# A change to a kernel

A Trainium2 kernel in raw Bass for eight cores. Each change is traced through the code before it is run; then its result is given, and at the end why.

## The inputs

From the reference program:

~~~python
D_MODEL = 1024
BATCH = 8
SEQ = 2048
DEPTH = 4
HEAD_DIM = 64
CONV_WIDTH = 3 * D_MODEL // 8
POOL_WIDTH = D_MODEL // 4
SGU_WIDTH = D_MODEL - CONV_WIDTH - POOL_WIDTH
CONV_HEADS = CONV_WIDTH // HEAD_DIM
SGU_HEADS = SGU_WIDTH // HEAD_DIM
POOL_WINDOWS = (2, 4, 8, 16)
POOL_GROUPS = len(POOL_WINDOWS)
POOL_GROUP_DIM = POOL_WIDTH // POOL_GROUPS
CONV_K = 3
CHUNK = 128
MIX_WIDTH = CONV_WIDTH + POOL_WIDTH + SGU_WIDTH
IN_WIDTH = 3 * CONV_WIDTH + POOL_WIDTH + 2 * SGU_WIDTH
D_FF = -(-8 * D_MODEL // (3 * 256)) * 256
ALPHA = float((2 * DEPTH) ** 0.25)
BETA = float((8 * DEPTH) ** -0.25)
LN_EPS = 1e-5
kernel_name = "hybrid_conv_pool_sgu_deepnorm"
def setup_inputs(seed: int = 0) -> dict:
    key = jax.random.key(seed)
    ks = jax.random.split(key, 16)
    f32 = jnp.float32
    nrm = lambda k, shape: jax.random.normal(k, shape, dtype=f32)
    x = nrm(ks[0], (BATCH, SEQ, D_MODEL))
    w_in = nrm(ks[1], (DEPTH, D_MODEL, IN_WIDTH)) * D_MODEL ** -0.5
    w_conv = nrm(ks[2], (DEPTH, CONV_K, CONV_WIDTH)) * CONV_K ** -0.5
    w_pool = nrm(ks[3], (DEPTH, POOL_GROUPS, POOL_GROUP_DIM, POOL_GROUP_DIM)) * POOL_GROUP_DIM ** -0.5
    pool_scale = 1.0 + 0.1 * nrm(ks[4], (DEPTH, POOL_WIDTH))
    sgu_ln_g = 1.0 + 0.1 * nrm(ks[5], (DEPTH, SGU_WIDTH))
    w_spatial = nrm(ks[6], (DEPTH, SGU_HEADS, CHUNK, CHUNK)) * CHUNK ** -0.5
    b_spatial = 1.0 + 0.1 * nrm(ks[7], (DEPTH, SGU_HEADS, CHUNK))
    w_o = nrm(ks[8], (DEPTH, MIX_WIDTH, D_MODEL)) * (MIX_WIDTH ** -0.5) * BETA
    ln1_g = 1.0 + 0.1 * nrm(ks[9], (DEPTH, D_MODEL))
    ln1_b = 0.02 * nrm(ks[10], (DEPTH, D_MODEL))
    w_gate_up = nrm(ks[11], (DEPTH, D_MODEL, 2 * D_FF)) * D_MODEL ** -0.5
    w_down = nrm(ks[12], (DEPTH, D_FF, D_MODEL)) * (D_FF ** -0.5) * BETA
    ln2_g = 1.0 + 0.1 * nrm(ks[13], (DEPTH, D_MODEL))
    ln2_b = 0.02 * nrm(ks[14], (DEPTH, D_MODEL))
    return {"x": x, "w_in": w_in, "w_conv": w_conv, "w_pool": w_pool,
            "pool_scale": pool_scale, "sgu_ln_g": sgu_ln_g, "w_spatial": w_spatial,
            "b_spatial": b_spatial, "w_o": w_o, "ln1_g": ln1_g, "ln1_b": ln1_b,
            "w_gate_up": w_gate_up, "w_down": w_down, "ln2_g": ln2_g, "ln2_b": ln2_b}
~~~

## The kernel

This version passes the check below. Parts that the changes do not touch are left out, as marked.

~~~python
import numpy as np
import concourse.bass as bass
import concourse.mybir as mybir
from concourse.bass_utils import run_bass_kernel_spmd
from contextlib import ExitStack
F32 = mybir.dt.float32
BF16 = mybir.dt.bfloat16
AF = mybir.ActivationFunctionType
ALU = mybir.AluOpType
AX = mybir.AxisListType.X
DEPTH = 4
D = 1024
SEQ = 2048
NT = 16
NG = 4
C0 = 384
PW = 256
SW = 384
DFF = 2816
NFF = DFF // 128
ALPHA = float((2 * DEPTH) ** 0.25)
EPS = 1e-5
POOL_WINDOWS = (2, 4, 8, 16)
SLABS = ((0, 12), (12, 10))
SLOTS = 8
LOADS = 77
CHUNKS = (("p", 0), ("p", 1), ("xa", 0), ("gc", 0), ("gb", 0), ("xa", 1), ("gc", 1), ("gb", 1),
          ("xa", 2), ("gc", 2), ("gb", 2), ("u", 0), ("u", 1), ("u", 2))
CHUNK_AT = {c: (q // 2, q % 2) for q, c in enumerate(CHUNKS)}
CHUNK_COL = {"xa": 0, "gb": C0, "gc": 2 * C0, "p": 3 * C0, "u": 3 * C0 + PW}
V_COL = 3 * C0 + PW + SW
# ... lines 32 to 45 left out
def vtile(l, i):
    return 16 * l + i
def pair(l, n, c):
    return 2 * (4 * l + n) + c
def triple(l, n, j):
    return 3 * (4 * l + n) + j
def unit(l, n, u):
    return 5 * (4 * l + n) + u
def otile(l, i, nh):
    return 96 * l + 2 * i + nh
def dtile(l, h, s, i, nh):
    return 96 * l + 32 + 16 * (2 * h + s) + 2 * i + nh
def norm(l, w, i):
    return 32 * l + 16 * w + i
def group(l, h, m):
    return 22 * (2 * l + h) + m
def gload(h, m):
    return 11 + 33 * h + m + (6 if m >= 12 else 0)
def dload(h, s, q):
    return 11 + 33 * h + (12, 28)[s] + q
def build_program():
    nc = bass.Bass("TRN2", target_bir_lowering=False, dynamic_dma_scratch_size=4096)
    dr = lambda name, shape, dt=F32, kind="ExternalInput": nc.dram_tensor(name, shape, dt, kind=kind)
# ... lines 69 to 87 left out
    with ExitStack() as es:
        sb = lambda n, s, d=F32: es.enter_context(nc.sbuf_tensor(n, s, d))
        sem = lambda n: es.enter_context(nc.semaphore(n))
        X = sb("X", [128, NT, D])
        XT = sb("XT", [128, 8, SEQ], BF16)
        BIG = sb("BIG", [128, 8 * SEQ], BF16)
        W = [sb(f"W{r}", [128, 2048], BF16) for r in range(SLOTS)]
        VW = sb("VW", [128, 3, 1536], BF16)
        GBUF = sb("GBUF", [128, D])
        BBUF = sb("BBUF", [128, D])
        ident_b = sb("ident_b", [128, 128], BF16)
        maskT = sb("maskT", [128, 128])
        WMT = sb("WMT", [128, 6, 128], BF16)
        BT = sb("BT", [128, 3, 128])
        GSG = [sb(f"GSG{p}", [128, 3]) for p in range(2)]
        WC = [sb(f"WC{p}", [128, 3, 3]) for p in range(2)]
        PSC = [sb(f"PSC{p}", [128, 2]) for p in range(2)]
        WPBD = [sb(f"WPBD{p}", [128, 2, 128], BF16) for p in range(2)]
        PINV = sb("PINV", [128, 2, 16])
        PINVW = sb("PINVW", [128, 2])
        FLAG = sb("FLAG", [128, 1])
        CNH = sb("CNH", [128, 8])
        CEPS = sb("CEPS", [128, 8])
        HALO = sb("HALO", [128, 5, 16])
        VN = [sb(f"VN{p}", [128, SW], BF16) for p in range(5)]
        XB = [sb(f"XB{p}", [128, D], BF16) for p in range(2)]
        SQ = sb("SQ", [128, D], BF16)
        VR = sb("VR", [128, 4 * SW])
        TR = sb("TR", [128, 6 * 528])
        ER = sb("ER", [128, 3 * 512])
        SM = [sb(f"SM{p}", [128, 8, 6]) for p in range(6)]
        MV = sb("MV", [128, 32, 6])
        PS = [es.enter_context(nc.psum_tensor(f"P{b}", [128, 512], F32)) for b in range(8)]
        VB = [VR[:, SW * p:SW * (p + 1)] for p in range(4)]
        TB = [TR[:, 528 * p:528 * (p + 1)] for p in range(6)]
        EB = [ER[:, 512 * p:512 * (p + 1)] for p in range(3)]
        MIX = BIG[:].rearrange("p (k t) -> p k t", t=SEQ)
        ACT_ = BIG[:, 0:12 * 1024].rearrange("p (k t) -> p k t", t=1024)
        SPARE = [BIG[:, 12 * 1024 + 1024 * q:12 * 1024 + 1024 * (q + 1)].bitcast(F32) for q in range(4)]
        FU = [VR[:, 0:512], VR[:, 512:1024]]
        FV = [VR[:, 1024:1536], EB[0]]
        FW = [EB[1], EB[2]]
        FG = [SPARE[0], SPARE[1]]
        BX = TR[:, 0:3072].bitcast(BF16).rearrange("p (j k t) -> p j k t", j=3, t=512)
        d_x = [sem(f"d_x{i}") for i in range(NT)]
        d_id, d_const, d_par, d_wsp, d_gb, d_wp, d_out = (sem(n) for n in ("d_id", "d_const", "d_par", "d_wsp", "d_gb", "d_wp", "d_out"))
        d_w = [sem(f"d_w{r}") for r in range(SLOTS)]
        d_v = [sem(f"d_v{r}") for r in range(2)]
        d_xt = [sem(f"d_xt{r}") for r in range(2)]
        m_v, m_p, m_po, m_xa, m_gc, m_gb, m_u, m_sg, m_out, m_tr, m_fu, m_fv, m_fx, m_fy, m_fv2, m_fx2, m_fu2 = (
            sem(n) for n in ("m_v", "m_p", "m_po", "m_xa", "m_gc", "m_gb", "m_u", "m_sg", "m_out", "m_tr",
                             "m_fu", "m_fv", "m_fx", "m_fy", "m_fv2", "m_fx2", "m_fu2"))
        a_vg, a_vq, a_p, a_po, a_xa, a_tb, a_u, a_sq, a_cast, a_xt, a_fu, a_fv, a_fw, a_g1, a_g2 = (
            sem(n) for n in ("a_vg", "a_vq", "a_p", "a_po", "a_xa", "a_tb", "a_u", "a_sq", "a_cast", "a_xt", "a_fu", "a_fv", "a_fw", "a_g1", "a_g2"))
        (v_id, v_cast0, v_sum, v_mean, v_m2, v_var, v_vn, v_pch, v_pd, v_z, v_y, v_conv, v_sga, v_sg, v_wmt, v_res, v_nm, v_ve, v_gam, v_beta,
         v_wsum, v_bsum, v_c21, v_c12, v_c11, v_t22, v_wread, v_bread) = (
            sem(n) for n in ("v_id", "v_cast0", "v_sum", "v_mean", "v_m2", "v_var", "v_vn", "v_pch", "v_pd", "v_z", "v_y", "v_conv", "v_sga", "v_sg",
                             "v_wmt", "v_res", "v_nm", "v_ve", "v_gam", "v_beta", "v_wsum", "v_bsum", "v_c21", "v_c12", "v_c11", "v_t22", "v_wread", "v_bread"))
        g_init, g_veps, g_vpow, g_vsub, g_halo, g_keep, g_padd, g_lpow, g_c22, g_o1, g_o2 = (
            sem(n) for n in ("g_init", "g_veps", "g_vpow", "g_vsub", "g_halo", "g_keep", "g_padd", "g_lpow", "g_c22", "g_o1", "g_o2"))
        where = {}
        def slot(l, pos):
            return (LOADS * l + pos) % SLOTS
        def loaded(l, pos):
            return 16 * ((LOADS * l + pos) // SLOTS + 1)
        def used_up(k):
            l, pos = divmod(k, LOADS)
            if pos < 7:
                c, j = CHUNKS[2 * pos + 1]
                if c == "p":
                    return m_p, pair(l, 3, j) + 1
                return {"xa": m_xa, "gc": m_gc, "gb": m_gb, "u": m_u}[c], triple(l, 3, j) + 1
            if pos < 11:
                return m_out, otile(l, 15, 1) + 1
            h, p = divmod(pos - 11, 33)
            if p < 12:
                return m_fu2, group(l, h, p) + 1
            if p < 18:
                return m_out, dtile(l, h, 0, 7, 1) + 1
            if p < 28:
                return m_fu2, group(l, h, p - 6) + 1
            return m_out, dtile(l, h, 1, 7, 1) + 1
        def tset(l, n, u):
            s = 3 * (unit(l, n, u) % 2)
            return TB[s], TB[s + 1], TB[s + 2]
        def set_free(l, n, u):
            k = unit(l, n, u) - 2
            if k < 0:
                return None
            g, q = divmod(k, 5)
            return (m_po, 2 * g + q + 1) if q < 2 else (v_conv, 3 * g + q - 2 + 1)
        v3 = lambda h: h.rearrange("p (h d) -> p h d", d=64)
        def tensor_program(e):
            freed = []
            def bank(key, done, value):
                k = len(freed)
                if k >= 8:
                    e.wait_ge(*freed[k - 8])
                freed.append((done, value))
                where[key] = k % 8
                return PS[k % 8]
            def transposes(q):
                e.wait_ge(v_cast0, q + 1)
                o = bank(("t", q), a_xt, q + 1)[:].bitcast(BF16).rearrange("p (k t) -> p k t", t=128)
                for k in range(8):
                    r = e.transpose(o[:, k, :], XB[q % 2][:, k * 128:(k + 1) * 128], ident_b[:])
                r.then_inc(m_tr, 1)
# ... lines 195 to 207 left out
            def chunk(l, n, c, j, signal, done, value):
                pos, half = CHUNK_AT[(c, j)]
                if n == 0 and half == 0:
                    e.wait_ge(d_w[slot(l, pos)], loaded(l, pos))
                o = bank((c, l, n, j), done, value)
                w = W[slot(l, pos)][:].rearrange("p (h kc n) -> p h kc n", h=2, n=128)
                for k in range(8):
                    r = e.matmul(o[:], lhsT=w[:, half, k, :], rhs=XT[:, k, n * 512:(n + 1) * 512], start=(k == 0), stop=(k == 7))
                r.then_inc(signal, 1)
            def pool_out(l, n, c):
                if n == 0 and c == 0:
                    e.wait_ge(d_wp, 64 * (l + 1))
                e.wait_ge(v_pd, pair(l, n, c) + 1)
                z, ta, tb = tset(l, n, c)
                o = bank(("po", l, n, c), a_po, pair(l, n, c) + 1)
                e.matmul(o[:], lhsT=WPBD[l % 2][:, c, :], rhs=ta.bitcast(BF16)[:, 0:512], start=True, stop=True).then_inc(m_po, 1)
            def spatial(l, n, j):
                if j == 0:
                    e.wait_ge(v_vn, vtile(l, 4 * n + 3) + 1)
                    if n == 0:
                        e.wait_ge(v_wmt, 2 * (l + 1))
                o = bank(("sg", l, n, j), v_sg, triple(l, n, j) + 1)
                for t in range(4):
                    vn = VN[vtile(l, 4 * n + t) % 5]
                    for h in range(2):
                        r = e.matmul(o[64 * h:64 * h + 64, t * 128:(t + 1) * 128], lhsT=vn[:, (2 * j + h) * 64:(2 * j + h + 1) * 64], rhs=WMT[:, 2 * j + h, :],
                                     start=True, stop=True)
                r.then_inc(m_sg, 1)
            def out_tile(l, i, nh):
# ... lines 237 to 244 left out
                k0 = otile(l, i, nh)
                o = bank(("o", k0), v_res, k0 + 1)
                for k in range(8):
                    w = W[slot(l, 7 + k // 2)][:].rearrange("p (kc n) -> p kc n", n=D)
                    r = e.matmul(o[:], lhsT=MIX[:, k, i * 128:(i + 1) * 128], rhs=w[:, k % 2, nh * 512:(nh + 1) * 512], start=(k == 0), stop=(k == 7))
                r.then_inc(m_out, 1)
            def gate_up(l, h, m):
                g = group(l, h, m)
                c0 = 1024 * h
                w = W[slot(l, gload(h, m))][:].rearrange("p (b k n) -> p b k n", b=4, n=128)
                s = VW[:, g % 3, :].rearrange("p (b k n) -> p b k n", b=3, n=128)
                e.wait_ge(v_wsum, g + 1)
                if m == 0:
                    e.wait_ge(v_bsum, 2 * (2 * l + h) + 2)
                def product(o, lhs, rhs, first, signal):
                    for k in range(4):
                        r = e.matmul(o[:], lhsT=lhs[:, k, :], rhs=rhs(k), start=(first and k == 0), stop=(k == 3), skip_group_check=not first)
                    r.then_inc(signal, 1)
                ou = bank(("fu", g), v_t22, g + 1)
                product(ou, s[:, 1], lambda k: XT[:, k, c0:c0 + 512], True, m_fu)
                ov = bank(("fv", g), a_fw, g + 1)
                product(ov, s[:, 2], lambda k: XT[:, 4 + k, c0 + 512:c0 + 1024], True, m_fv)
                ox = bank(("fx", g), a_g1, g + 1)
                product(ox, w[:, 3], lambda k: XT[:, 4 + k, c0:c0 + 512], True, m_fx)
                oy = bank(("fy", g), v_c12, g + 1)
                product(oy, w[:, 0], lambda k: XT[:, k, c0 + 512:c0 + 1024], True, m_fy)
                e.wait_ge(a_fv, g + 1)
                product(ov, s[:, 0], lambda k: BX[:, 0, k, :], False, m_fv2)
                e.wait_ge(v_c21, g + 1)
                product(ox, w[:, 1], lambda k: BX[:, 2, k, :], False, m_fx2)
                e.wait_ge(a_fu, g + 1)
                product(ou, w[:, 2], lambda k: BX[:, 1, k, :], False, m_fu2)
            def down(l, h, s):
                m0, nk = SLABS[s]
                for q in range(nk // 2):
                    e.wait_ge(d_w[slot(l, dload(h, s, q))], loaded(l, dload(h, s, q)))
                ws = [W[slot(l, dload(h, s, q))][:].rearrange("p (kc n) -> p kc n", n=D) for q in range(nk // 2)]
                def products(o, i, nh, ks):
                    for k in ks:
                        r = e.matmul(o[:], lhsT=ACT_[:, k, i * 128:(i + 1) * 128], rhs=ws[k // 2][:, k % 2, nh * 512:(nh + 1) * 512], start=(k == 0), stop=(k == nk - 1))
                    return r
                e.wait_ge(g_o2, group(l, h, m0 + nk - 2) + 1)
                first = [bank(("o", dtile(l, h, s, 0, nh)), v_res, dtile(l, h, s, 0, nh) + 1) for nh in range(2)]
                for nh in range(2):
                    products(first[nh], 0, nh, range(nk - 1))
                e.wait_ge(g_o1, group(l, h, m0 + nk - 1) + 1)
                e.wait_ge(g_o2, group(l, h, m0 + nk - 1) + 1)
                for nh in range(2):
                    products(first[nh], 0, nh, (nk - 1,)).then_inc(m_out, 1)
                for i in range(1, 8):
                    for nh in range(2):
                        o = bank(("o", dtile(l, h, s, i, nh)), v_res, dtile(l, h, s, i, nh) + 1)
                        products(o, i, nh, range(nk)).then_inc(m_out, 1)
            e.wait_ge(v_id, 1)
            for q in range(4):
                transposes(q)
            for l in range(DEPTH):
                for n in range(NG):
                    first = l == 0 and n < NG - 1
                    for t in range(4):
                        value_tile(l, 4 * n + t)
                    if l > 0:
                        e.wait_ge(d_xt[0], 16 * (norm(l - 1, 1, 4 * n + 2) // 2 + 1))
                    chunk(l, n, "p", 0, m_p, a_p, pair(l, n, 0) + 1)
# ... lines 309 to 325 left out
                for h in range(2):
                    for s, (m0, nm) in enumerate(SLABS):
                        for m in range(m0, m0 + nm):
                            gate_up(l, h, m)
                        down(l, h, s)
        def scalar_program(e):
            def evict(q):
                e.wait_ge(m_tr, q + 1)
                p = PS[where[("t", q)]][:].bitcast(BF16).rearrange("p (k t) -> p k t", t=128)
                e.activation(out=XT[:, :, q * 128:(q + 1) * 128], in_=p, func=AF.Copy).then_inc(a_xt, 1)
            def value_gelu(l, i):
                k = vtile(l, i)
                e.wait_ge(m_v, k + 1)
                if k >= 4:
                    e.wait_ge(v_vn, k - 4 + 1)
                p = PS[where[("v", k)]]
                e.activation(out=VB[k % 4], in_=p[:, 0:SW], func=AF.Gelu).then_inc(a_vg, 1)
                e.wait_ge(a_vg, k + 1)
                e.activation(out=p[:, 0:SW], in_=VB[k % 4], func=AF.Square).then_inc(a_vq, 1)
            def pool_in(l, n, c):
                e.wait_ge(m_p, pair(l, n, c) + 1)
                e.wait_ge(g_halo, unit(l, n, c) + 1)
                z, ta, tb = tset(l, n, c)
                e.activation(out=z[:, 16:528], in_=PS[where[("p", l, n, c)]][:], func=AF.Copy).then_inc(a_p, 1)
            def pool_out(l, n, c):
                e.wait_ge(m_po, pair(l, n, c) + 1)
                e.activation(out=MIX[:, 3 + c, n * 512:(n + 1) * 512], in_=PS[where[("po", l, n, c)]][:], func=AF.Identity,
                             scale=PSC[l % 2][:, c:c + 1]).then_inc(a_po, 1)
            def conv_xa(l, n, j):
                e.wait_ge(m_xa, triple(l, n, j) + 1)
                e.wait_ge(g_halo, unit(l, n, 2 + j) + 1)
                z, ta, tb = tset(l, n, 2 + j)
                e.activation(out=ta[:, 0:512], in_=PS[where[("xa", l, n, j)]][:], func=AF.Copy).then_inc(a_xa, 1)
            def conv_tap(l, n, j):
                e.wait_ge(v_z, triple(l, n, j) + 1)
                z, ta, tb = tset(l, n, 2 + j)
                e.activation(out=tb[:, 0:512], in_=z[:, 16:528], func=AF.Copy, scale=WC[l % 2][:, j, 2:3]).then_inc(a_tb, 1)
            def gate_gelu(l, n, j):
                k = triple(l, n, j)
                e.wait_ge(m_u, k + 1)
                if k >= 3:
                    e.wait_ge(v_sg, k - 3 + 1)
                e.activation(out=EB[j], in_=PS[where[("u", l, n, j)]][:], func=AF.Gelu).then_inc(a_u, 1)
            def squares(l, w, i):
                k = norm(l, w, i)
                e.wait_ge(v_nm, k + 1)
                e.activation(out=SQ[:], in_=X[:, i, :], func=AF.Square, bias=MV[:, k % 32, 2:3], accum_out=MV[:, k % 32, 3:4]).then_inc(a_sq, 1)
            def cast(l, w, i):
                k = norm(l, w, i)
                if l == DEPTH - 1 and w == 1:
                    return
                e.wait_ge(v_beta, k + 1)
                if k >= 2:
                    e.wait_ge(d_xt[k % 2], 16 * (k // 2))
                else:
                    e.wait_ge(m_tr, 16)
                e.activation(out=XB[k % 2][:], in_=X[:, i, :], func=AF.Copy).then_inc(a_cast, 1)
            def copy_u(g):
                e.wait_ge(m_fu, g + 1)
                if g >= 2:
                    e.wait_ge(g_o1, g - 2 + 1)
                e.activation(out=FU[g % 2], in_=PS[where[("fu", g)]][:], func=AF.Copy).then_inc(a_fu, 1)
            def copy_v(g):
                e.wait_ge(m_fv, g + 1)
                if g >= 2:
                    e.wait_ge(g_o2, g - 2 + 1)
                e.activation(out=FV[g % 2], in_=PS[where[("fv", g)]][:], func=AF.Copy).then_inc(a_fv, 1)
            def copy_w(g):
                e.wait_ge(m_fv2, g + 1)
                e.activation(out=FW[g % 2], in_=PS[where[("fv", g)]][:], func=AF.Copy).then_inc(a_fw, 1)
            def silu_1(g):
                e.wait_ge(v_c11, g + 1)
                e.activation(out=FG[g % 2], in_=PS[where[("fx", g)]][:], func=AF.Silu).then_inc(a_g1, 1)
            def silu_2(g):
                e.wait_ge(g_c22, g + 1)
                e.activation(out=FV[g % 2], in_=FV[g % 2], func=AF.Silu).then_inc(a_g2, 1)
            for q in range(4):
                evict(q)
            for l in range(DEPTH):
                e.wait_ge(d_par, 144 * (l + 1))
                for n in range(NG):
                    first = l == 0 and n < NG - 1
                    for t in range(4):
                        if n == 0 and l > 0 and t < 3:
                            cast(l - 1, 1, 13 + t)
                        value_gelu(l, 4 * n + t)
                    pool_in(l, n, 0)
                    pool_in(l, n, 1)
                    if first:
                        evict(4 * n + 4)
                    for j in range(3):
# ... lines 417 to 428 left out
                for h in range(2):
                    for s, (m0, nm) in enumerate(SLABS):
                        for m in range(m0, m0 + nm):
                            g = group(l, h, m)
                            copy_u(g)
                            copy_v(g)
                            if m > m0:
                                silu_2(g - 1)
                            copy_w(g)
# ... lines 438 to 447 left out
        def vector_program(e):
            chain = [0]
            def value_stats(l, i):
# ... lines 451 to 453 left out
                e.tensor_reduce(out=r(0), in_=v3(VB[k % 4]), axis=AX, op=ALU.add).then_inc(v_sum, 1)
                e.tensor_reduce(out=r(1), in_=v3(PS[where[("v", k)]][:, 0:SW]), axis=AX, op=ALU.add).then_inc(v_sum, 1)
                e.wait_ge(v_sum, 2 * k + 1)
                e.tensor_scalar(out=r(2), in0=r(0), scalar1=1.0 / 64, scalar2=None, op0=ALU.mult).then_inc(v_mean, 1)
                e.wait_ge(v_mean, k + 1)
                e.tensor_tensor(out=r(3), in0=r(2), in1=r(2), op=ALU.mult).then_inc(v_m2, 1)
                e.wait_ge(v_m2, k + 1)
                e.wait_ge(v_sum, 2 * k + 2)
                e.scalar_tensor_tensor(out=r(4), in0=r(1), scalar=1.0 / 64, in1=r(3), op0=ALU.mult, op1=ALU.subtract).then_inc(v_var, 1)
            def value_norm(l, i):
                k = vtile(l, i)
                e.wait_ge(g_vsub, k + 1)
                e.wait_ge(g_vpow, k + 1)
                if k >= 5:
                    e.wait_ge(m_sg, 3 * ((k - 5) // 4) + 3)
                e.tensor_tensor(out=v3(VN[k % 5][:]), in0=v3(VB[k % 4]), in1=SM[k % 6][:, 6, :].unsqueeze(2).to_broadcast([128, 6, 64]), op=ALU.mult).then_inc(v_vn, 1)
            def follow(inst):
                chain[0] += 1
                inst.then_inc(v_pch, 1)
            def pooling(l, n, c):
                z, ta, tb = tset(l, n, c)
                e.wait_ge(g_padd, pair(l, n, c) + 1)
                sh, st = (2, 3) if c == 0 else (8, 15)
                if c == 1:
# ... lines 478 to 490 left out
            def conv_z(l, n, j):
                k = triple(l, n, j)
                z, ta, tb = tset(l, n, 2 + j)
                e.wait_ge(m_gc, k + 1)
                e.wait_ge(a_xa, k + 1)
                e.tensor_tensor(out=z[:, 16:528], in0=PS[where[("gc", l, n, j)]][:], in1=ta[:, 0:512], op=ALU.mult).then_inc(v_z, 1)
            def conv_taps(l, n, j):
                k = triple(l, n, j)
                z, ta, tb = tset(l, n, 2 + j)
                e.wait_ge(a_tb, k + 1)
                e.scalar_tensor_tensor(out=tb[:, 0:512], in0=z[:, 15:527], scalar=WC[l % 2][:, j, 1:2], in1=tb[:, 0:512], op0=ALU.mult, op1=ALU.add).then_inc(v_y, 1)
                e.wait_ge(v_y, 2 * k + 1)
                e.scalar_tensor_tensor(out=tb[:, 0:512], in0=z[:, 14:526], scalar=WC[l % 2][:, j, 0:1], in1=tb[:, 0:512], op0=ALU.mult, op1=ALU.add).then_inc(v_y, 1)
            def conv_out(l, n, j):
                k = triple(l, n, j)
                z, ta, tb = tset(l, n, 2 + j)
                e.wait_ge(m_gb, k + 1)
                e.wait_ge(v_y, 2 * k + 2)
                e.tensor_tensor(out=MIX[:, j, n * 512:(n + 1) * 512], in0=PS[where[("gb", l, n, j)]][:], in1=tb[:, 0:512], op=ALU.mult).then_inc(v_conv, 1)
            def spatial_bias(l, n, j):
                k = triple(l, n, j)
                m = PS[where[("sg", l, n, j)]][:].rearrange("p (a t) -> p a t", t=128)
                e.wait_ge(m_sg, k + 1)
                e.scalar_tensor_tensor(out=m, in0=m, scalar=GSG[l % 2][:, j:j + 1], in1=BT[:, j, :].unsqueeze(1).to_broadcast([128, 4, 128]),
                                       op0=ALU.mult, op1=ALU.add).then_inc(v_sga, 1)
            def spatial_gate(l, n, j):
                k = triple(l, n, j)
                e.wait_ge(v_sga, k + 1)
                e.wait_ge(a_u, k + 1)
                e.tensor_tensor(out=MIX[:, 5 + j, n * 512:(n + 1) * 512], in0=PS[where[("sg", l, n, j)]][:], in1=EB[j], op=ALU.mult).then_inc(v_sg, 1)
            def spatial_weights(l):
                e.wait_ge(d_wsp, 32 * (l + 1))
                if l > 0:
                    e.wait_ge(m_sg, triple(l - 1, 3, 2) + 1)
                for k in range(2):
                    e.tensor_tensor(out=WMT[:, 3 * k:3 * k + 3, :], in0=SPARE[2 + k][:, 0:384].rearrange("p (h t) -> p h t", t=128),
                                    in1=maskT[:].unsqueeze(1).to_broadcast([128, 3, 128]), op=ALU.mult).then_inc(v_wmt, 1)
            def residual(k, i, nh, alpha, kn):
                xs = X[:, i, nh * 512:(nh + 1) * 512]
                e.wait_ge(m_out, k + 1)
                e.scalar_tensor_tensor(out=xs, in0=xs, scalar=alpha, in1=PS[where[("o", k)]][:], op0=ALU.mult, op1=ALU.add,
                                       accum_out=None if kn is None else MV[:, kn % 32, nh:nh + 1]).then_inc(v_res, 1)
            def mean(l, w, i):
                k = norm(l, w, i)
                last = otile(l, i, 1) if w == 0 else dtile(l, i // 8, 1, i % 8, 1)
                e.wait_ge(v_res, last + 1)
                mv = MV[:, k % 32, :]
                e.tensor_scalar(out=mv[:, 2:3], in0=mv[:, 0:1], scalar1=mv[:, 1:2], scalar2=-1.0 / D, op0=ALU.add, op1=ALU.mult).then_inc(v_nm, 1)
            def variance(l, w, i):
                k = norm(l, w, i)
                mv = MV[:, k % 32, :]
                e.wait_ge(a_sq, k + 1)
                e.tensor_scalar(out=mv[:, 4:5], in0=mv[:, 3:4], scalar1=1.0 / D, scalar2=EPS, op0=ALU.mult, op1=ALU.add).then_inc(v_ve, 1)
            def gamma(l, w, i):
                k = norm(l, w, i)
                if i == 0:
                    e.wait_ge(d_gb, 32 * (2 * l + w + 1))
                e.wait_ge(a_sq, k + 1)
                e.scalar_tensor_tensor(out=X[:, i, :], in0=X[:, i, :], scalar=MV[:, k % 32, 2:3], in1=GBUF[:], op0=ALU.add, op1=ALU.mult).then_inc(v_gam, 1)
            def beta(l, w, i):
                k = norm(l, w, i)
                e.wait_ge(v_gam, k + 1)
                e.wait_ge(g_lpow, k + 1)
                e.scalar_tensor_tensor(out=X[:, i, :], in0=X[:, i, :], scalar=MV[:, k % 32, 5:6], in1=BBUF[:], op0=ALU.mult, op1=ALU.add).then_inc(v_beta, 1)
            def token_sums(l, h, c):
                at = 1024 * h + 256 * c
# ... lines 557 to 559 left out
                if l + h > 0:
                    e.wait_ge(m_fu2, group(l, h, 0))
                cols = slice(256 * c, 256 * c + 256)
                n1 = XT[:, :, at:at + 256].rearrange("p (b k) t -> p b k t", b=2)
                n2 = XT[:, :, at + 512:at + 768].rearrange("p (b k) t -> p b k t", b=2)
                e.scalar_tensor_tensor(out=BX[:, 0, :, cols], in0=n1[:, 0], scalar=-1.0, in1=n2[:, 1], op0=ALU.mult, op1=ALU.subtract).then_inc(v_bread, 1)
                e.tensor_tensor(out=BX[:, 1:3, :, cols], in0=n1, in1=n2, op=ALU.add).then_inc(v_bread, 1)
                e.wait_ge(v_bread, 2 * (2 * (2 * l + h) + c) + 2)
                b12_b21 = [[8 * SEQ, 128], [4 * SEQ - 512, 2], [SEQ, 4], [1, 256]]
                b22_b11 = [[8 * SEQ, 128], [-4 * SEQ - 512, 2], [SEQ, 4], [1, 256]]
                e.tensor_tensor(out=bass.AP(XT, at + 512, b12_b21), in0=bass.AP(XT, at + 512, b12_b21), in1=bass.AP(XT, 4 * SEQ + at + 512, b22_b11),
                                op=ALU.subtract).then_inc(v_bsum, 1)
            def weight_sums_1(l, h, m):
                g = group(l, h, m)
                pos = gload(h, m)
                w = W[slot(l, pos)]
                e.wait_ge(d_w[slot(l, pos)], loaded(l, pos))
                if g >= 3:
                    e.wait_ge(m_fu2, g - 3 + 1)
                b = w[:].rearrange("p (b n) -> p b n", n=512)
                s = VW[:, g % 3, :].rearrange("p (b n) -> p b n", n=512)
                e.tensor_tensor(out=s[:, 0:2, :], in0=bass.AP(w, 0, [[2048, 128], [1024, 2], [1, 512]]), in1=b[:, 3, :].unsqueeze(1).to_broadcast([128, 2, 512]), op=ALU.add).then_inc(v_wread, 1)
                e.tensor_tensor(out=s[:, 2, :], in0=b[:, 0, :], in1=b[:, 1, :], op=ALU.add).then_inc(v_wread, 1)
            def weight_sums_2(l, h, m):
                e.wait_ge(v_wread, 2 * group(l, h, m) + 2)
                w = W[slot(l, gload(h, m))]
                e.tensor_tensor(out=bass.AP(w, 512, [[2048, 128], [512, 2], [1, 512]]), in0=bass.AP(w, 512, [[2048, 128], [-512, 2], [1, 512]]),
                                in1=bass.AP(w, 1536, [[2048, 128], [-512, 2], [1, 512]]), op=ALU.subtract).then_inc(v_wsum, 1)
            def sum_21(g):
                e.wait_ge(m_fx, g + 1)
                e.wait_ge(a_fu, g + 1)
                e.tensor_tensor(out=FU[g % 2], in0=PS[where[("fx", g)]][:], in1=FU[g % 2], op=ALU.add).then_inc(v_c21, 1)
            def sum_12(g):
                e.wait_ge(m_fy, g + 1)
                e.wait_ge(a_fv, g + 1)
                e.tensor_tensor(out=FV[g % 2], in0=PS[where[("fy", g)]][:], in1=FV[g % 2], op=ALU.add).then_inc(v_c12, 1)
            def sum_11(g):
                e.wait_ge(m_fx2, g + 1)
                e.wait_ge(a_fw, g + 1)
                e.tensor_tensor(out=PS[where[("fx", g)]][:], in0=PS[where[("fx", g)]][:], in1=FW[g % 2], op=ALU.subtract).then_inc(v_c11, 1)
            def part_22(g):
                e.wait_ge(m_fu2, g + 1)
                e.wait_ge(v_c11, g + 1)
                e.tensor_tensor(out=FW[g % 2], in0=FW[g % 2], in1=PS[where[("fu", g)]][:], op=ALU.add).then_inc(v_t22, 1)
            def cast_in(i):
                e.wait_ge(d_x[i], 16)
                if i >= 2:
                    e.wait_ge(m_tr, i - 2 + 1)
                e.tensor_copy(out=XB[i % 2][:], in_=X[:, i, :]).then_inc(v_cast0, 1)
            e.wait_ge(d_id, 16)
            e.tensor_copy(out=ident_b[:], in_=VB[0][:, 0:128]).then_inc(v_id, 1)
            for i in range(4):
                cast_in(i)
            e.wait_ge(d_const, 64)
            spatial_weights(0)
            for l in range(DEPTH):
                e.wait_ge(d_par, 144 * (l + 1))
                for n in range(NG):
                    first = l == 0 and n < NG - 1
                    for t in range(4):
                        if n == 0 and l > 0 and t < 2:
                            if t == 0:
                                variance(l - 1, 1, 15)
# ... lines 623 to 659 left out
                        variance(l, 0, i - 1)
                    if i < NT:
                        mean(l, 0, i)
                    if 1 <= i < 9:
                        gamma(l, 0, i - 1)
                    if 2 <= i < 10:
                        beta(l, 0, i - 2)
                    if i in (11, 12):
                        weight_sums_1(l, 0, i - 11)
                        weight_sums_2(l, 0, i - 11)
                    if i in (13, 14):
                        token_sums(l, 0, i - 13)
                for h in range(2):
                    for s, (m0, nm) in enumerate(SLABS):
                        for m in range(m0, m0 + nm):
                            g = group(l, h, m)
                            sum_21(g)
                            sum_12(g)
                            if m + 2 < m0 + nm:
                                weight_sums_1(l, h, m + 2)
                                weight_sums_2(l, h, m + 2)
                            sum_11(g)
                            part_22(g)
                        if h == 0 and s == 0 and l + 1 < DEPTH:
                            spatial_weights(l + 1)
                        for i in range(8):
                            t = 8 * h + i
                            if s == 0:
                                gamma(l, h, i + (0 if h else 8))
                                residual(dtile(l, h, 0, i, 0), t, 0, ALPHA, None)
                                beta(l, h, i + (0 if h else 8))
                                residual(dtile(l, h, 0, i, 1), t, 1, ALPHA, None)
                            else:
                                residual(dtile(l, h, 1, i, 0), t, 0, 1.0, norm(l, 1, t))
                                residual(dtile(l, h, 1, i, 1), t, 1, 1.0, norm(l, 1, t))
                                if i >= 1:
                                    variance(l, 1, t - 1)
                                mean(l, 1, t)
                                if h == 0 and i in (3, 4):
                                    token_sums(l, 1, i - 3)
                                if h == 1 and i >= 1:
                                    gamma(l, 1, t - 1)
# ... lines 702 to 716 left out
        def gpsimd_program(e):
# ... lines 718 to 733 left out
            def value_weights(l):
                if l > 0:
                    e.wait_ge(m_fu2, group(l - 1, 1, 21) + 1)
                for q in range(2):
                    e.dma_start(out=VW[:, q, :], in_=w_v_d[l, q]).then_inc(d_v[q], 16)
            def pool_weights(l):
                for c in range(2):
                    for h in range(2):
                        e.dma_start(out=WPBD[l % 2][h * 64:(h + 1) * 64, c, h * 64:(h + 1) * 64], in_=w_pool_d[l, 2 * c + h]).then_inc(d_wp, 16)
            def value_sub(l, i):
                k = vtile(l, i)
                e.wait_ge(v_mean, k + 1)
                e.tensor_tensor(out=v3(VB[k % 4]), in0=v3(VB[k % 4]), in1=SM[k % 6][:, 2, :].unsqueeze(2).to_broadcast([128, 6, 64]),
                                op=ALU.subtract).then_inc(g_vsub, 1)
            def value_rstd(l, i):
                k = vtile(l, i)
                r = lambda q: SM[k % 6][:, q, :]
                e.wait_ge(v_var, k + 1)
                e.tensor_tensor(out=r(5), in0=r(4), in1=CEPS[:, 0:6], op=ALU.add).then_inc(g_veps, 1)
                e.wait_ge(g_veps, k + 1)
                e.tensor_tensor(out=r(6), in0=r(5), in1=CNH[:, 0:6], op=ALU.pow).then_inc(g_vpow, 1)
            def halo(l, n, u):
                z, ta, tb = tset(l, n, u)
                free = set_free(l, n, u)
                if free is not None:
                    e.wait_ge(*free)
                if n == 0 and u == 0 and l > 0:
                    e.wait_ge(m_fu2, group(l - 1, 1, 21) + 1)
                if n == 0:
                    e.memset(z[:, 0:16], 0.0).then_inc(g_halo, 1)
                else:
                    e.wait_ge(g_keep, (3 * l + n - 1) * 5 + u + 1)
                    e.tensor_copy(out=z[:, 0:16], in_=HALO[:, u, :]).then_inc(g_halo, 1)
            def keep(l, n, u):
                if n < NG - 1:
                    z, ta, tb = tset(l, n, u)
                    if u < 2:
                        e.wait_ge(a_p, pair(l, n, u) + 1)
                    else:
                        e.wait_ge(v_z, triple(l, n, u - 2) + 1)
                    e.tensor_copy(out=HALO[:, u, :], in_=z[:, 512:528]).then_inc(g_keep, 1)
            def pool_add(l, n, c):
                z, ta, tb = tset(l, n, c)
                e.wait_ge(a_p, pair(l, n, c) + 1)
                e.wait_ge(g_halo, unit(l, n, c) + 1)
                e.tensor_tensor(out=ta[:, 1:528], in0=z[:, 1:528], in1=z[:, 0:527], op=ALU.add).then_inc(g_padd, 1)
            def rstd(l, w, i):
                k = norm(l, w, i)
                e.wait_ge(v_ve, k + 1)
                e.tensor_tensor(out=MV[:, k % 32, 5:6], in0=MV[:, k % 32, 4:5], in1=CNH[:, 0:1], op=ALU.pow).then_inc(g_lpow, 1)
            def gated(l, h, m):
                g = group(l, h, m)
                ml = m - 12 if m >= 12 else m
                e.wait_ge(v_t22, g + 1)
                e.wait_ge(v_c12, g + 1)
                e.tensor_tensor(out=FW[g % 2], in0=FV[g % 2], in1=FW[g % 2], op=ALU.subtract).then_inc(g_c22, 1)
                e.wait_ge(a_g1, g + 1)
                e.wait_ge(v_c21, g + 1)
                e.tensor_tensor(out=ACT_[:, ml, 0:512], in0=FG[g % 2], in1=FU[g % 2], op=ALU.mult).then_inc(g_o1, 1)
                e.wait_ge(a_g2, g + 1)
                e.wait_ge(g_c22, g + 1)
                e.tensor_tensor(out=ACT_[:, ml, 512:1024], in0=FV[g % 2], in1=FW[g % 2], op=ALU.mult).then_inc(g_o2, 1)
            e.memset(CEPS[:], EPS).then_inc(g_init, 1)
            e.memset(CNH[:], -0.5).then_inc(g_init, 1)
            for p in range(2):
                e.memset(WPBD[p][:], 0.0).then_inc(g_init, 1)
            value_weights(0)
            loads_to(8)
            e.wait_ge(g_init, 4)
            pool_weights(0)
            for l in range(DEPTH):
                base = LOADS * l
                for n in range(NG):
                    for t in range(4):
                        if n == 0 and l > 0 and t == 0:
                            rstd(l - 1, 1, 15)
                        value_sub(l, 4 * n + t)
# ... lines 811 to 851 left out
        def sync_program(e):
            def norm_params(l, w):
                for buf, name in ((GBUF, f"ln{w + 1}_g"), (BBUF, f"ln{w + 1}_b")):
                    e.dma_start(out=buf[:], in_=bass.AP(ln_h[name], l * D, [[0, 128], [1, D]])).then_inc(d_gb, 16)
            def mixer_params(l):
                p = l % 2
                for k in range(2):
                    e.dma_start(out=SPARE[2 + k][:, 0:384].rearrange("p (h t) -> p h t", t=128), in_=w_spT_d[l][:, 3 * k:3 * k + 3, :]).then_inc(d_wsp, 16)
                for j in range(3):
                    for h in range(2):
                        e.dma_start(out=BT[64 * h:64 * h + 64, j, :], in_=bass.AP(b_sp_h, l * 768 + (2 * j + h) * 128, [[0, 64], [1, 128]])).then_inc(d_par, 16)
                e.dma_start(out=GSG[p][:], in_=sgu_gT_d[l]).then_inc(d_par, 16)
                e.dma_start(out=WC[p][:], in_=w_convT_d[l]).then_inc(d_par, 16)
                e.dma_start(out=PSC[p][:], in_=pscale_d[l]).then_inc(d_par, 16)
            def transpose(l, w, i):
                k = norm(l, w, i)
                e.wait_ge(a_cast, k + 1)
                if w == 1:
                    e.wait_ge(m_fu2, group(l, i // 8, 21) + 1)
                else:
                    e.wait_ge(m_u, triple(l, 3, 2) + 1)
                e.dma_start_transpose(out=XT[:, :, i * 128:(i + 1) * 128], in_=XB[k % 2][:]).then_inc(d_xt[k % 2], 16)
# ... lines 874 to 883 left out
            for l in range(DEPTH):
                for i in range(NT):
                    transpose(l, 0, i)
                    if i == 7 and l + 1 < DEPTH:
                        e.wait_ge(m_out, otile(l, 15, 1) + 1)
                        mixer_params(l + 1)
                e.wait_ge(v_beta, norm(l, 0, 15) + 1)
                norm_params(l, 1)
                if l + 1 < DEPTH:
# ... lines 893 to 895 left out
            for i in range(NT):
                e.wait_ge(v_beta, norm(DEPTH - 1, 1, i) + 1)
                e.dma_start(out=out_d[i * 128:(i + 1) * 128, :], in_=X[:, i, :]).then_inc(d_out, 16)
            e.wait_ge(d_out, 16 * NT)
# ... lines 900 to 932 left out
_NC_CACHE = {}
def kernel(**inputs):
    key = "full"
    if key not in _NC_CACHE:
        _NC_CACHE[key] = build_program()
    nc = _NC_CACHE[key]
    in_maps = [_host_inputs(inputs, b) for b in range(8)]
    res = run_bass_kernel_spmd(nc, in_maps, core_ids=list(range(8)))
    out = np.stack([np.asarray(r["out"], dtype=np.float32) for r in res.results], axis=0)
    return out
~~~

## The check

Each version is built for the chip and then run in the instruction-level simulator with its race detector on. The run must end, and the outputs must be finite and agree with the reference within bounds. A version can fail by a data race, a semaphore race, a deadlock, NaN or inf, wrong values, a read of memory that it has not written, or a refusal by the build. The simulator fills memory that was never written with NaN and refuses most reads of bytes that still belong to an earlier tile. The race detector takes semaphore waits and drains, with what follows from them, as order. Queue order serves between TensorE's matmuls and transposes, except in the row-tile case below; on another engine it does not order a compute instruction's write after an earlier compute instruction's read, whatever the distance. It also counts as data races, when nothing orders them, two engines on one PSUM bank and 32-partition quadrant, reads included; two matmuls from different row tiles of one tiling mode into one bank and quadrant; and two Pool instructions in which different Q7 cores both read or both write the same 16 partitions, the cores being counted from each operand's start partition. A wait on an engine's compute instruction covers its earlier compute instructions. Most reads of SBUF or PSUM bytes last written under another tensor's name are refused, padding included.

## Change 1, to the kernel above

~~~diff
--- before.py
+++ after.py
@@ -127,7 +127,6 @@
         FU = [VR[:, 0:512], VR[:, 512:1024]]
         FV = [VR[:, 1024:1536], EB[0]]
         FW = [EB[1], EB[2]]
-        FG = [SPARE[0], SPARE[1]]
         BX = TR[:, 0:3072].bitcast(BF16).rearrange("p (j k t) -> p j k t", j=3, t=512)
         d_x = [sem(f"d_x{i}") for i in range(NT)]
         d_id, d_const, d_par, d_wsp, d_gb, d_wp, d_out = (sem(n) for n in ("d_id", "d_const", "d_par", "d_wsp", "d_gb", "d_wp", "d_out"))
@@ -140,11 +139,11 @@
         a_vg, a_vq, a_p, a_po, a_xa, a_tb, a_u, a_sq, a_cast, a_xt, a_fu, a_fv, a_fw, a_g1, a_g2 = (
             sem(n) for n in ("a_vg", "a_vq", "a_p", "a_po", "a_xa", "a_tb", "a_u", "a_sq", "a_cast", "a_xt", "a_fu", "a_fv", "a_fw", "a_g1", "a_g2"))
         (v_id, v_cast0, v_sum, v_mean, v_m2, v_var, v_vn, v_pch, v_pd, v_z, v_y, v_conv, v_sga, v_sg, v_wmt, v_res, v_nm, v_ve, v_gam, v_beta,
-         v_wsum, v_bsum, v_c21, v_c12, v_c11, v_t22, v_wread, v_bread) = (
+         v_wsum, v_bsum, v_c21, v_c12, v_c11, v_t22, v_wread, v_bread, v_o1) = (
             sem(n) for n in ("v_id", "v_cast0", "v_sum", "v_mean", "v_m2", "v_var", "v_vn", "v_pch", "v_pd", "v_z", "v_y", "v_conv", "v_sga", "v_sg",
-                             "v_wmt", "v_res", "v_nm", "v_ve", "v_gam", "v_beta", "v_wsum", "v_bsum", "v_c21", "v_c12", "v_c11", "v_t22", "v_wread", "v_bread"))
-        g_init, g_veps, g_vpow, g_vsub, g_halo, g_keep, g_padd, g_lpow, g_c22, g_o1, g_o2 = (
-            sem(n) for n in ("g_init", "g_veps", "g_vpow", "g_vsub", "g_halo", "g_keep", "g_padd", "g_lpow", "g_c22", "g_o1", "g_o2"))
+                             "v_wmt", "v_res", "v_nm", "v_ve", "v_gam", "v_beta", "v_wsum", "v_bsum", "v_c21", "v_c12", "v_c11", "v_t22", "v_wread", "v_bread", "v_o1"))
+        g_init, g_veps, g_vpow, g_vsub, g_halo, g_keep, g_padd, g_lpow, g_c22, g_o2 = (
+            sem(n) for n in ("g_init", "g_veps", "g_vpow", "g_vsub", "g_halo", "g_keep", "g_padd", "g_lpow", "g_c22", "g_o2"))
         where = {}
         def slot(l, pos):
             return (LOADS * l + pos) % SLOTS
@@ -264,7 +263,7 @@
                 product(ou, s[:, 1], lambda k: XT[:, k, c0:c0 + 512], True, m_fu)
                 ov = bank(("fv", g), a_fw, g + 1)
                 product(ov, s[:, 2], lambda k: XT[:, 4 + k, c0 + 512:c0 + 1024], True, m_fv)
-                ox = bank(("fx", g), a_g1, g + 1)
+                ox = bank(("fx", g), v_o1, g + 1)
                 product(ox, w[:, 3], lambda k: XT[:, 4 + k, c0:c0 + 512], True, m_fx)
                 oy = bank(("fy", g), v_c12, g + 1)
                 product(oy, w[:, 0], lambda k: XT[:, k, c0 + 512:c0 + 1024], True, m_fy)
@@ -287,7 +286,7 @@
                 first = [bank(("o", dtile(l, h, s, 0, nh)), v_res, dtile(l, h, s, 0, nh) + 1) for nh in range(2)]
                 for nh in range(2):
                     products(first[nh], 0, nh, range(nk - 1))
-                e.wait_ge(g_o1, group(l, h, m0 + nk - 1) + 1)
+                e.wait_ge(v_o1, group(l, h, m0 + nk - 1) + 1)
                 e.wait_ge(g_o2, group(l, h, m0 + nk - 1) + 1)
                 for nh in range(2):
                     products(first[nh], 0, nh, (nk - 1,)).then_inc(m_out, 1)
@@ -383,7 +382,7 @@
             def copy_u(g):
                 e.wait_ge(m_fu, g + 1)
                 if g >= 2:
-                    e.wait_ge(g_o1, g - 2 + 1)
+                    e.wait_ge(v_o1, g - 2 + 1)
                 e.activation(out=FU[g % 2], in_=PS[where[("fu", g)]][:], func=AF.Copy).then_inc(a_fu, 1)
             def copy_v(g):
                 e.wait_ge(m_fv, g + 1)
@@ -395,7 +394,7 @@
                 e.activation(out=FW[g % 2], in_=PS[where[("fv", g)]][:], func=AF.Copy).then_inc(a_fw, 1)
             def silu_1(g):
                 e.wait_ge(v_c11, g + 1)
-                e.activation(out=FG[g % 2], in_=PS[where[("fx", g)]][:], func=AF.Silu).then_inc(a_g1, 1)
+                e.activation(out=PS[where[("fx", g)]][:], in_=PS[where[("fx", g)]][:], func=AF.Silu).then_inc(a_g1, 1)
             def silu_2(g):
                 e.wait_ge(g_c22, g + 1)
                 e.activation(out=FV[g % 2], in_=FV[g % 2], func=AF.Silu).then_inc(a_g2, 1)
@@ -601,6 +600,10 @@
                 e.wait_ge(m_fu2, g + 1)
                 e.wait_ge(v_c11, g + 1)
                 e.tensor_tensor(out=FW[g % 2], in0=FW[g % 2], in1=PS[where[("fu", g)]][:], op=ALU.add).then_inc(v_t22, 1)
+            def product_1(l, h, m):
+                g = group(l, h, m)
+                e.wait_ge(a_g1, g + 1)
+                e.tensor_tensor(out=ACT_[:, m - 12 if m >= 12 else m, 0:512], in0=PS[where[("fx", g)]][:], in1=FU[g % 2], op=ALU.mult).then_inc(v_o1, 1)
             def cast_in(i):
                 e.wait_ge(d_x[i], 16)
                 if i >= 2:
@@ -675,11 +678,14 @@
                             g = group(l, h, m)
                             sum_21(g)
                             sum_12(g)
+                            if m > m0:
+                                product_1(l, h, m - 1)
                             if m + 2 < m0 + nm:
                                 weight_sums_1(l, h, m + 2)
                                 weight_sums_2(l, h, m + 2)
                             sum_11(g)
                             part_22(g)
+                        product_1(l, h, m0 + nm - 1)
                         if h == 0 and s == 0 and l + 1 < DEPTH:
                             spatial_weights(l + 1)
                         for i in range(8):
@@ -787,9 +793,6 @@
                 e.wait_ge(v_t22, g + 1)
                 e.wait_ge(v_c12, g + 1)
                 e.tensor_tensor(out=FW[g % 2], in0=FV[g % 2], in1=FW[g % 2], op=ALU.subtract).then_inc(g_c22, 1)
-                e.wait_ge(a_g1, g + 1)
-                e.wait_ge(v_c21, g + 1)
-                e.tensor_tensor(out=ACT_[:, ml, 0:512], in0=FG[g % 2], in1=FU[g % 2], op=ALU.mult).then_inc(g_o1, 1)
                 e.wait_ge(a_g2, g + 1)
                 e.wait_ge(g_c22, g + 1)
                 e.tensor_tensor(out=ACT_[:, ml, 512:1024], in0=FV[g % 2], in1=FW[g % 2], op=ALU.mult).then_inc(g_o2, 1)
~~~

### Trace

1. Hunks in order.
- `FG = [SPARE[0], SPARE[1]]` goes; two 1024-column pieces of BIG lose their use in the FFN.
- Semaphore `v_o1` is added and `g_o1` dropped; the count is unchanged.
- `gate_up`: the release of bank `("fx", g)` moves from `a_g1` to `v_o1`.
- `down`: the wait before the last k moves from `g_o1` to `v_o1`.
- `copy_u`: the wait on `g - 2 + 1` moves from `g_o1` to `v_o1`.
- `silu_1`: output goes in place into the PSUM bank of fx.
- New Vector function `product_1`: reads the fx bank and `FU[g % 2]`, writes `ACT_[:, ml, 0:512]`, increments `v_o1`.
- Vector loop: `product_1(l, h, m - 1)` after `sum_12(g)`, plus one after the loop for the last m.
- `gated`: the two waits `a_g1`, `v_c21` and the first product go.

2. Are the new operands legal? `silu_1` reads and writes fp32 PSUM on ScalarE. `product_1` has one tensor input in PSUM and one in SBUF; the Trainium skill's PSUM page allows VectorE at most one PSUM tensor input, and that is met. The output is bf16 in SBUF. Both SBUF and PSUM operands start at partition 0. Legal.

3. Does the fx bank stay exclusive? A group takes four banks (fu, fv, fx, fy), so the fx bank of g is taken again by g + 2 or by a `down` tile, each after a wait on `v_o1` at g + 1. Within g: the PE writes, `sum_21` reads after `m_fx`, the PE accumulates after `v_c21`, `sum_11` writes after `m_fx2`, `silu_1` runs after `v_c11`, `product_1` runs after `a_g1`. One engine at a time, closed by those waits.

4. Is FU ordered for `product_1`? `sum_21(g)` wrote it on the same engine, and program order is no fence there, by the Trainium skill's VectorE page. However, `a_g1` at g + 1 follows `silu_1(g)`, which waited for `v_c11` at g + 1; `sum_11(g)` comes after `sum_21(g)` on Vector, so the write is covered. The next writer, `copy_u(g + 2)`, waits for `v_o1` at g + 1. FU lies in VR, reused by `value_gelu` of the next layer after `m_v`; the PE issues that tile after the last `down`, which waited on `v_o1`.

5. Do the waits form a cycle? Group 0: `sum_21(0)`, `sum_12(0)`, weight sums for 2, `sum_11(0)`, `part_22(0)`. Group 1: `sum_21(1)` needs `copy_u(1)` (no `v_o1` wait) and `m_fx` of 1; then `product_1(0)` needs `silu_1(0)`, which needs `v_c11` at 1, already given. Group 2: `copy_u(2)` needs `v_o1` at 1, given in iteration 1; the PE's `ox` needs the same. A middle trip, group 6: `copy_u` and `ox` need `v_o1` at 5, given by `product_1(4)` in iteration 5. The last, group 11: `product_1(10)` in the loop, `product_1(11)` behind it, which needs `silu_1(11)`. The call of `silu_1` lies in the left-out part of `scalar_program`; the printed waits show no cycle.

6. Is the write to `ACT_` safe against earlier readers? The previous slab's `down` and the out tiles read BIG on the PE before `gate_up(g)`. `product_1(g)` follows `a_g1`, hence `v_c11`, hence `m_fx2` of g, an instruction later on the PE. That write-after-read holds.

7. Is the write ordered before its readers in `down`? Take l = 0, h = 0, s = 0: m0 = 0, nk = 12. The PE does
`e.wait_ge(g_o2, group(l, h, m0 + nk - 2) + 1)`, that is `g_o2 >= 11`, and then `products(first[nh], 0, nh, range(nk - 1))`, which reads `ACT_[:, k, 0:128]` for k = 0 to 10. Columns 0 to 127 belong to the half 0:512.
Before the change, GpSimd wrote that half in `gated(10)` ahead of the `g_o2` increment for 10, so `g_o2 >= 11` covered both halves. Now `ACT_[:, 10, 0:512]` comes from `product_1(10)` on Vector, and `g_o2` says nothing direct of it. The `v_o1 >= 12` wait comes only after these matmuls.

8. Could another wait cover `product_1(10)`? Vector's order around it is: `sum_11(10)`, `part_22(10)`, `sum_21(11)`, `sum_12(11)`, `product_1(10)`, `sum_11(11)`, `part_22(11)`. A cover needs a signal from `product_1(10)` or from a later Vector instruction.
- `gate_up(11)` on the PE: bank `ou` waits for `v_t22 >= 10`, `ov` for `a_fw >= 10`, `ox` for `v_o1 >= 10`, which is `product_1(9)`, `oy` for `v_c12 >= 10`. Then `v_wsum >= 12`, given in iteration 9, `a_fv >= 12`, `v_c21 >= 12`, which is `sum_21(11)`, and `a_fu >= 12`. All of them fall before `product_1(10)`.
- The two banks `first` reuse those of fu and fv of group 10: `v_t22 >= 11` is `part_22(10)`, and `a_fw >= 11` is ScalarE's `copy_w(10)`. Both too early.
- `d_w` for the down weights: their slots are released through `used_up`, on `m_fu2`, a PE signal that comes no later than `gate_up(11)`.

9. Does `g_o2 >= 11` carry it in a roundabout way? `gated(10)` waits for `v_t22 >= 11`, `v_c12 >= 11` and `a_g2 >= 11`. `silu_2(10)` runs on ScalarE in iteration 11, after `copy_u(11)` and `copy_v(11)`. `copy_u(11)` waits for `v_o1 >= 10`, `copy_v(11)` for `g_o2 >= 10`; `silu_2(10)` itself waits for `g_c22 >= 11`. None reaches `product_1(10)`. The call of `gated` lies in the left-out part of `gpsimd_program`; the diff touches nothing there, and no printed line gives it a wait on Vector past `sum_12(11)`.

10. A concrete interleaving: `sum_21(11)` finishes, the PE runs the last fx and fu products and starts on `first`, while Vector may still run `sum_12(11)` or `product_1(10)`. The PE then reaches k = 10 with the write of `ACT_[:, 10, 0:512]` unordered. The second slab repeats it with nk = 10 and k = 8.

11. The wait before the last k, `v_o1` at m0 + nk, does cover k = nk - 1 and all tiles i >= 1. The remaining removal, `v_c21` in `gated`, went with the product that used FU, and `gated` still has its waits for FV and FW.

12. Weighing: operands, banks, FU and wait cycles close. The one fault is the read of row nk - 2, columns 0:128, in the early products of `down`, ordered only by `g_o2`, which no longer stands for the first half. The detector works by order, not by timing, so it should report this in the first layer's first slab, ahead of any comparison of values. The forecast is a data race on BIG between the Vector write and the PE read.

Verdict before the run: it fails with a data race (chance of passing: 4 in 100).

### Result

The version failed with a data race.

~~~text
RaceCondition: Single-core race (core 0)
READ(BIG) without proper synchronization with prior op WRITE(BIG) which is DVE instruction #394, but this READ is only synchronized with DVE instructions through #392.
Prior Instruction I-18739 : DVE TensorTensor out=[dt.bfloat16@BIG_set+10240:[[16384, 128], [1, 512]]] in=[dt.float32@P6_set:[[512, 128], [1, 512]], dt.float32@VR_set:[[1536, 128], [1, 512]]] op=AluOpType.mult  update:S[v_o1]++1
Current Instruction I-1766 :  PE Matmult out=[dt.float32@P4_set:[[512, 128], [1, 512]]] in=[dt.bfloat16@W4_set:[[2048, 128], [1, 512]], dt.bfloat16@BIG_set+10240:[[16384, 128], [1, 128]]] start_tensor_calc=False stop_tensor_calc=False tile_size=(128, 128) tile_position=(0, 0) 
~~~

## Trying a fix

Step 7 found this fault. BIG_set+10240 is row 10 (10 × 1024); DVE #394 is `product_1(10)`, while #392 is `sum_21(11)`, covered through `v_c21`. The early matmuls in `down` need their own `v_o1` wait; both slabs pass through that line.

~~~diff
--- before.py
+++ after.py
@@ -283,4 +283,5 @@
                         r = e.matmul(o[:], lhsT=ACT_[:, k, i * 128:(i + 1) * 128], rhs=ws[k // 2][:, k % 2, nh * 512:(nh + 1) * 512], start=(k == 0), stop=(k == nk - 1))
                     return r
+                e.wait_ge(v_o1, group(l, h, m0 + nk - 2) + 1)
                 e.wait_ge(g_o2, group(l, h, m0 + nk - 2) + 1)
                 first = [bank(("o", dtile(l, h, s, 0, nh)), v_res, dtile(l, h, s, 0, nh) + 1) for nh in range(2)]
~~~

`v_o1 >= 11` comes from `product_1(10)`, so rows 0 to 10 are written before the early products; the second slab gets the same cover for its row 8. No cycle is seen: `product_1(10)` follows `sum_12(11)`, whose matmuls the PE has already issued, and needs only `silu_1(10)`. The later wait still covers the last row. The remaining risk is a fault further on that the first hid, or a left-out order of `silu_1`. Chance of passing: 90 in 100.

The patched version passed the check.

The run confirms that waiting for `v_o1` at `m0 + nk - 2` orders the early reads in both slabs, and that the left-out `silu_1` calls close no wait cycle; the patched version was not run on a chip. The patch cures the fault and keeps the whole change. The early matmuls on the rows before `nk - 2` now also wait for `product_1` of row `nk - 2`. No other printed place needs mending.

## Why change 1 failed

The deciding rule, from the Trainium skill's architecture page, is that engines run independently unless a semaphore orders them. In the first kernel `gated` made both halves on GpSimd, the first ahead of its `g_o2` increment, so the one wait on `g_o2` also covered columns 0:512. A chip could read a stale row (not run).

The trace in hindsight. The cause reached is the real one. Steps 7 and 8 decided it and hold: one shows what `g_o2` no longer stands for, the other that no signal known to the PE comes from the write or from a later Vector instruction. Step 8 lists `v_wsum >= 12` after the bank waits, while `gate_up` waits for it ahead of them; nothing turns on that. Steps 5 and 9 rested partly on left-out calls of `silu_1` and `gated`. The patched version ended and passed, which settles the doubt about a wait cycle. The repeat in the second slab is not shown by the message; it rests on the code, where the same line serves both slabs.

To carry over. When one of several writes that a later write's semaphore on the same engine also covers moves to another engine, list every wait on that semaphore, including those for an earlier count, and check which of the moved bytes each one was covering.
